# Expert down projection made token-major, so that the transposes go and the scatter uses four PSUM banks

A Trainium2 kernel in raw Bass, reviewed for correctness before it was run.

## The reference

~~~python
import math
import jax, jax.numpy as jnp
from jax import lax
import numpy as np
D_MODEL = 1024
BATCH = 1
SEQ = 256
DEPTH = 2
DEC_BATCH = 8
DEC_SEQ = 1
PAST_LEN = 2048
PAGE_SIZE = 128
D_CONV = D_MODEL // 2
DW_WIDTH = 31
N_HEADS = 4
HEAD_K = 128
HEAD_V = 128
QK_CONV = 4
CHUNK = 64
D_DELTA_K = N_HEADS * HEAD_K
D_DELTA_V = N_HEADS * HEAD_V
CONV_DIM = 2 * D_DELTA_K + D_DELTA_V
D_FF = ((8 * D_MODEL // 3 + 127) // 128) * 128
N_EXPERTS = 8
TOP_K = 2
D_FF_EXPERT = D_FF
N_DENSE = (DEPTH + 1) // 2
N_MOE = DEPTH // 2
EPS = 1e-6
OFF_GLU = 0
OFF_QKV = OFF_GLU + 2 * D_CONV
OFF_Z = OFF_QKV + CONV_DIM
OFF_A = OFF_Z + D_DELTA_V
OFF_B = OFF_A + N_HEADS
OFF_GATE_A = OFF_B + N_HEADS
OFF_GATE_B = OFF_GATE_A + D_MODEL
N_IN = OFF_GATE_B + D_MODEL
kernel_name = 'conformer_gated_deltanet_hybrid_step'
def _rmsnorm(x, g):
    xf = x.astype(jnp.float32)
    y = xf * lax.rsqrt(jnp.mean(xf * xf, axis=-1, keepdims=True) + EPS)
    return (y * g.astype(jnp.float32)).astype(x.dtype)
def _l2norm(t):
    return t * lax.rsqrt(jnp.sum(t * t, axis=-1, keepdims=True) + EPS)
def _causal_depthwise_conv(x, buf, w):
    xp = jnp.concatenate([buf.astype(x.dtype), x], axis=1)
    y = lax.conv_general_dilated(
        xp, w[:, None, :].astype(x.dtype), window_strides=(1,), padding='VALID',
        dimension_numbers=('NWC', 'WIO', 'NWC'), feature_group_count=x.shape[-1])
    new_buf = xp[:, xp.shape[1] - (w.shape[0] - 1):]
    return y, new_buf
def _gated_delta_rule(q, k, v, beta, g, S0):
    Bn, T, H, _ = q.shape
    C = min(CHUNK, T)
    pad = (-T) % C
    n = (T + pad) // C
    def blocks(t):
        t = jnp.pad(t, [(0, 0), (0, pad)] + [(0, 0)] * (t.ndim - 2))
        t = t.reshape((Bn, n, C) + t.shape[2:])
        return jnp.moveaxis(t, 3, 1)
    q, k, v, beta, g = blocks(q), blocks(k), blocks(v), blocks(beta), blocks(g)
    gc = jnp.cumsum(g, axis=-1)
    idx = jnp.arange(C)
    tril = idx[:, None] >= idx[None, :]
    strict = idx[:, None] > idx[None, :]
    diff = gc[..., :, None] - gc[..., None, :]
    L = jnp.where(tril, jnp.exp(jnp.where(tril, diff, 0.0)), 0.0)
    kb = k * beta[..., None]
    M = jnp.where(strict, jnp.einsum('bhnid,bhnjd->bhnij', kb, k) * L, 0.0)
    eye = jnp.eye(C, dtype=jnp.float32)
    Tm = lax.linalg.triangular_solve(eye + M, jnp.broadcast_to(eye, M.shape),
                                     left_side=True, lower=True, unit_diagonal=True)
    u = jnp.einsum('bhnij,bhnjv->bhniv', Tm, v * beta[..., None])
    w = jnp.einsum('bhnij,bhnjk->bhnik', Tm, kb * jnp.exp(gc)[..., None])
    a_intra = jnp.einsum('bhnik,bhnjk->bhnij', q, k) * L
    qg = q * jnp.exp(gc)[..., None]
    g_last = gc[..., -1]
    kd = k * jnp.exp(g_last[..., None] - gc)[..., None]
    dl = jnp.exp(g_last)
    xs = (jnp.moveaxis(u, 2, 0), jnp.moveaxis(w, 2, 0), jnp.moveaxis(a_intra, 2, 0),
          jnp.moveaxis(qg, 2, 0), jnp.moveaxis(kd, 2, 0), jnp.moveaxis(dl, 2, 0))
    def step(S, inp):
        u_c, w_c, a_c, qg_c, kd_c, dl_c = inp
        v_new = u_c - jnp.einsum('bhik,bhkv->bhiv', w_c, S)
        o = jnp.einsum('bhik,bhkv->bhiv', qg_c, S) + jnp.einsum('bhij,bhjv->bhiv', a_c, v_new)
        S = S * dl_c[..., None, None] + jnp.einsum('bhik,bhiv->bhkv', kd_c, v_new)
        return S, o
    S, o = lax.scan(step, S0, xs)
    o = jnp.transpose(o, (1, 0, 3, 2, 4)).reshape(Bn, n * C, H, o.shape[-1])[:, :T]
    return o, S
def _conformer_conv(glu, buf, dw_w, dw_b, ln_g, ln_b, w_out):
    u = glu[..., :D_CONV] * jax.nn.sigmoid(glu[..., D_CONV:])
    c, new_buf = _causal_depthwise_conv(u, buf, dw_w)
    c = (c + dw_b).astype(jnp.float32)
    mu = jnp.mean(c, axis=-1, keepdims=True)
    var = jnp.mean(jnp.square(c - mu), axis=-1, keepdims=True)
    c = (c - mu) * lax.rsqrt(var + EPS) * ln_g.astype(jnp.float32) + ln_b.astype(jnp.float32)
    c = jax.nn.silu(c).astype(glu.dtype)
    return c @ w_out, new_buf
def _gated_deltanet(qkv, z, a, b, conv_buf, S0, conv_w, a_log, dt_bias, o_norm_g, w_out):
    Bn, T, _ = qkv.shape
    f32 = jnp.float32
    c, new_buf = _causal_depthwise_conv(qkv, conv_buf, conv_w)
    c = jax.nn.silu(c.astype(f32))
    q = c[..., :D_DELTA_K].reshape(Bn, T, N_HEADS, HEAD_K)
    k = c[..., D_DELTA_K:2 * D_DELTA_K].reshape(Bn, T, N_HEADS, HEAD_K)
    v = c[..., 2 * D_DELTA_K:].reshape(Bn, T, N_HEADS, HEAD_V)
    q = _l2norm(q) * (HEAD_K ** -0.5)
    k = _l2norm(k)
    beta = jax.nn.sigmoid(b.astype(f32))
    g = -jnp.exp(a_log.astype(f32)) * jax.nn.softplus(a.astype(f32) + dt_bias.astype(f32))
    o, S = _gated_delta_rule(q, k, v, beta, g, S0.astype(f32))
    o = o * lax.rsqrt(jnp.mean(o * o, axis=-1, keepdims=True) + EPS) * o_norm_g.astype(f32)
    o = o * jax.nn.silu(z.astype(f32).reshape(Bn, T, N_HEADS, HEAD_V))
    y = o.reshape(Bn, T, D_DELTA_V).astype(qkv.dtype) @ w_out
    return y, new_buf, S.astype(S0.dtype)
def _swiglu(h, wg, wu, wd):
    return (jax.nn.silu(h @ wg) * (h @ wu)) @ wd
def _moe(h, router, wg, wu, wd):
    logits = jnp.einsum('btd,de->bte', h.astype(jnp.float32), router.astype(jnp.float32))
    top_v, top_i = lax.top_k(logits, TOP_K)
    probs = jax.nn.softmax(top_v, axis=-1)
    gates = jnp.sum(jax.nn.one_hot(top_i, N_EXPERTS, dtype=jnp.float32) * probs[..., None], axis=-2)
    y = jnp.zeros_like(h)
    for e in range(N_EXPERTS):
        y = y + gates[..., e:e + 1].astype(h.dtype) * _swiglu(h, wg[e], wu[e], wd[e])
    return y
def _trunk(x, S0, qkv0, dw0, P):
    news_S, news_q, news_d = [], [], []
    for l in range(DEPTH):
        h = _rmsnorm(x, P['norm1_g'][l])
        p = h @ P['w_in'][l]
        yA, dbuf = _conformer_conv(p[..., OFF_GLU:OFF_QKV], dw0[l], P['dw_w'][l], P['dw_b'][l],
                                   P['ln_g'][l], P['ln_b'][l], P['w_conv_out'][l])
        yB, qbuf, S = _gated_deltanet(p[..., OFF_QKV:OFF_Z], p[..., OFF_Z:OFF_A], p[..., OFF_A:OFF_B],
                                      p[..., OFF_B:OFF_GATE_A], qkv0[l], S0[l], P['qkv_conv_w'][l],
                                      P['a_log'][l], P['dt_bias'][l], P['o_norm_g'][l], P['w_delta_out'][l])
        merged = (jax.nn.sigmoid(p[..., OFF_GATE_A:OFF_GATE_B]) * yA
                  + jax.nn.sigmoid(p[..., OFF_GATE_B:N_IN]) * yB)
        x = x + merged @ P['w_o'][l]
        h2 = _rmsnorm(x, P['norm2_g'][l])
        i = l // 2
        if l % 2 == 0:
            x = x + _swiglu(h2, P['ffn_w_gate'][i], P['ffn_w_up'][i], P['ffn_w_down'][i])
        else:
            x = x + _moe(h2, P['router_w'][i], P['exp_w_gate'][i], P['exp_w_up'][i], P['exp_w_down'][i])
        news_S.append(S)
        news_q.append(qbuf)
        news_d.append(dbuf)
    y = _rmsnorm(x, P['final_norm_g'])
    return y, jnp.stack(news_S), jnp.stack(news_q), jnp.stack(news_d)
def setup_inputs(seed: int = 0) -> dict:
    key = jax.random.key(seed)
    ks = iter(jax.random.split(key, 40))
    def nrm(shape, scale):
        return scale * jax.random.normal(next(ks), shape, jnp.float32)
    x_prompt = nrm((BATCH, SEQ, D_MODEL), 1.0)
    x_sample = nrm((DEC_BATCH, DEC_SEQ, D_MODEL), 1.0)
    state_delta = nrm((DEPTH, DEC_BATCH, N_HEADS, HEAD_K, HEAD_V), 0.1)
    state_qkv_conv = nrm((DEPTH, DEC_BATCH, QK_CONV - 1, CONV_DIM), 1.0)
    state_dwconv = nrm((DEPTH, DEC_BATCH, DW_WIDTH - 1, D_CONV), 0.5)
    norm1_g = 1.0 + nrm((DEPTH, D_MODEL), 0.02)
    w_in = nrm((DEPTH, D_MODEL, N_IN), D_MODEL ** -0.5)
    qkv_conv_w = nrm((DEPTH, QK_CONV, CONV_DIM), QK_CONV ** -0.5)
    a_log = jnp.log(jax.random.uniform(next(ks), (DEPTH, N_HEADS), jnp.float32, 1.0, 16.0))
    dt = jnp.exp(jax.random.uniform(next(ks), (DEPTH, N_HEADS), jnp.float32,
                                    math.log(1e-3), math.log(1e-1)))
    dt_bias = dt + jnp.log(-jnp.expm1(-dt))
    o_norm_g = 1.0 + nrm((DEPTH, HEAD_V), 0.02)
    w_delta_out = nrm((DEPTH, D_DELTA_V, D_MODEL), D_DELTA_V ** -0.5)
    dw_w = nrm((DEPTH, DW_WIDTH, D_CONV), DW_WIDTH ** -0.5)
    dw_b = nrm((DEPTH, D_CONV), 0.02)
    ln_g = 1.0 + nrm((DEPTH, D_CONV), 0.02)
    ln_b = nrm((DEPTH, D_CONV), 0.02)
    w_conv_out = nrm((DEPTH, D_CONV, D_MODEL), D_CONV ** -0.5)
    w_o = nrm((DEPTH, D_MODEL, D_MODEL), D_MODEL ** -0.5)
    norm2_g = 1.0 + nrm((DEPTH, D_MODEL), 0.02)
    ffn_w_gate = nrm((N_DENSE, D_MODEL, D_FF), D_MODEL ** -0.5)
    ffn_w_up = nrm((N_DENSE, D_MODEL, D_FF), D_MODEL ** -0.5)
    ffn_w_down = nrm((N_DENSE, D_FF, D_MODEL), D_FF ** -0.5)
    router_w = nrm((N_MOE, D_MODEL, N_EXPERTS), D_MODEL ** -0.5)
    exp_w_gate = nrm((N_MOE, N_EXPERTS, D_MODEL, D_FF_EXPERT), D_MODEL ** -0.5)
    exp_w_up = nrm((N_MOE, N_EXPERTS, D_MODEL, D_FF_EXPERT), D_MODEL ** -0.5)
    exp_w_down = nrm((N_MOE, N_EXPERTS, D_FF_EXPERT, D_MODEL), D_FF_EXPERT ** -0.5)
    final_norm_g = 1.0 + nrm((D_MODEL,), 0.02)
    return {'x_prompt': x_prompt, 'x_sample': x_sample, 'state_delta': state_delta,
            'state_qkv_conv': state_qkv_conv, 'state_dwconv': state_dwconv,
            'norm1_g': norm1_g, 'w_in': w_in, 'qkv_conv_w': qkv_conv_w, 'a_log': a_log,
            'dt_bias': dt_bias, 'o_norm_g': o_norm_g, 'w_delta_out': w_delta_out,
            'dw_w': dw_w, 'dw_b': dw_b, 'ln_g': ln_g, 'ln_b': ln_b, 'w_conv_out': w_conv_out,
            'w_o': w_o, 'norm2_g': norm2_g, 'ffn_w_gate': ffn_w_gate, 'ffn_w_up': ffn_w_up,
            'ffn_w_down': ffn_w_down, 'router_w': router_w, 'exp_w_gate': exp_w_gate,
            'exp_w_up': exp_w_up, 'exp_w_down': exp_w_down, 'final_norm_g': final_norm_g}
def reference(x_prompt, x_sample, state_delta, state_qkv_conv, state_dwconv,
              norm1_g, w_in, qkv_conv_w, a_log, dt_bias, o_norm_g, w_delta_out,
              dw_w, dw_b, ln_g, ln_b, w_conv_out, w_o, norm2_g,
              ffn_w_gate, ffn_w_up, ffn_w_down, router_w, exp_w_gate, exp_w_up, exp_w_down,
              final_norm_g):
    P = dict(norm1_g=norm1_g, w_in=w_in, qkv_conv_w=qkv_conv_w, a_log=a_log, dt_bias=dt_bias,
             o_norm_g=o_norm_g, w_delta_out=w_delta_out, dw_w=dw_w, dw_b=dw_b, ln_g=ln_g,
             ln_b=ln_b, w_conv_out=w_conv_out, w_o=w_o, norm2_g=norm2_g,
             ffn_w_gate=ffn_w_gate, ffn_w_up=ffn_w_up, ffn_w_down=ffn_w_down,
             router_w=router_w, exp_w_gate=exp_w_gate, exp_w_up=exp_w_up,
             exp_w_down=exp_w_down, final_norm_g=final_norm_g)
    nb = x_prompt.shape[0]
    S0_p = jnp.zeros((DEPTH, nb, N_HEADS, HEAD_K, HEAD_V), state_delta.dtype)
    q0_p = jnp.zeros((DEPTH, nb, QK_CONV - 1, CONV_DIM), state_qkv_conv.dtype)
    d0_p = jnp.zeros((DEPTH, nb, DW_WIDTH - 1, D_CONV), state_dwconv.dtype)
    y_prompt, S_p, q_p, d_p = _trunk(x_prompt, S0_p, q0_p, d0_p, P)
    y_sample, S_s, q_s, d_s = _trunk(x_sample, state_delta, state_qkv_conv, state_dwconv, P)
    return (y_prompt, y_sample, S_p, q_p, d_p, S_s, q_s, d_s)
_drawn_inputs = setup_inputs
def setup_inputs(seed=0):
    import zlib
    import numpy as np
    out = dict(_drawn_inputs(seed))
    spreads = {}
    factors = {}
    for name, (base, spread) in spreads.items():
        noise = np.random.default_rng([zlib.crc32(name.encode()), seed]).standard_normal(out[name].shape)
        drawn = base * np.exp(spread * noise) if base else spread * noise
        out[name] = __import__('jax').numpy.asarray(drawn.astype(out[name].dtype))
    for name, factor in factors.items():
        out[name] = (out[name] * factor).astype(out[name].dtype)
    return out
~~~

## The kernel before

This version passed the check below.

Parts that the change does not touch are left out, as marked.

~~~python
from contextlib import ExitStack
import numpy as np
import concourse.bass as bass
from concourse import mybir
ALU = mybir.AluOpType
ACT = mybir.ActivationFunctionType
F32 = mybir.dt.float32
AX_X = mybir.AxisListType.X
P = 128
D = 1024
KD = D // P
TP = 256
NB = 8
T = TP + NB
NC = TP // P
H = 4
U = NC * H
DEPTH = 2
DW = 31
QW = 4
CT = 4
QT = 12
FT = 22
NE = 8
EPS = 1e-6
N_PROJ = 40
GLU0, GATE0 = 16, 24
N_MIX = 8
N_WO = 8
N_FFN = 66
N_LAYER = N_PROJ + N_MIX + N_WO
RING = 22
LEVELS = 7
CAP = 96
MAX_JOBS = (2 * T + NE * (CAP - 1)) // CAP + 1
SAMPLE_ROW = P - NB
def first_position(section):
    return {"mix0": 0, "ffn": 3 * RING, "mix1": 6 * RING, "experts": 9 * RING}[section]
def build(nc, a, o):
    ctx = ExitStack()
    with ctx:
        def sb(name, shape, dt=F32):
            return ctx.enter_context(nc.sbuf_tensor(name, [P] + list(shape), dt))
        def sem(name):
            return ctx.enter_context(nc.semaphore(name))
# ... lines 46 to 63 left out
        psum = ctx.enter_context(nc.psum_tensor("psum", [P, 8, 512], F32))
        def pair(b):
            return psum[:, b:b + 2, :].rearrange("p b (u i) -> p (b u) i", i=P)
        def units(w):
            return work[:, w, :].rearrange("p (u i) -> p u i", i=P)
        pads = work[:, 3:7, :].rearrange("p a b -> p (a b)")
        q_pad = pads[:, 0:QT * (QW - 1 + TP)].rearrange("p (t n) -> p t n", t=QT)
        q_win = pads[:, QT * (QW - 1 + TP):QT * (QW - 1 + TP + NB * QW)].rearrange(
            "p (t b n) -> p t b n", t=QT, b=NB)
        sq_qk = gs[:, 0:2 * H, :]
        act_all = work[:, 0:6, :].rearrange("p a b -> p (a b)")[:, 0:FT * T].rearrange("p (f t) -> p f t", t=T)
        silu_g = work[:, 6, 0:3 * T].rearrange("p (r t) -> p r t", t=T)
        h_tok = gs[:, :, :].rearrange("p k t -> p (k t)")[:, 0:3 * D].rearrange("p (m d) -> p m d", m=3)
        act_job = work[:, 0:3, :].rearrange("p a b -> p (a b)")[:, 0:FT * CAP].rearrange("p (f s) -> p f s", s=CAP)
        h_job = work[:, 3, 0:KD * CAP].rearrange("p (k s) -> p k s", s=CAP)
        y_job = work[:, 4, 0:KD * CAP].rearrange("p (k s) -> p k s", s=CAP)
        y_tok = work[0:CAP, 5, :]
        silu_job = work[:, 6, 0:3 * CAP].rearrange("p (r s) -> p r s", s=CAP)
        put = work[0:CAP, 7, 0:T]
        put_2 = work[0:CAP, 7, T:2 * T]
        take = work[:, 8, 0:3 * CAP].rearrange("p (m s) -> p m s", m=3)
        rows4 = c[:, :, :]
        sq = gs[:, 0:KD, :]
        def glu_gate(j):
            return work[:, 8, (j % 2) * T:(j % 2 + 1) * T]
        vmask = work[:, 0:4, :].rearrange("p a (u d) -> p (a u) d", d=P)
        at = {}
        pos = 0
        for name, n in PARAMS:
            at[name] = pos
            pos += n
# ... lines 95 to 137 left out
        jobs = ctx.enter_context(nc.sbuf_tensor("jobs", [P, MAX_JOBS + 1], mybir.dt.int32))
# ... lines 139 to 209 left out
        down_taken = sem("down_taken")
        router_mm = sem("router_mm")
        gates_exp_in = sem("gates_exp_in")
        gates_exp = sem("gates_exp")
        h_tr = sem("h_tr")
        h_tok_done = sem("h_tok_done")
        chosen = sem("chosen")
        ranks_mm = sem("ranks_mm")
        jobs_done = sem("jobs_done")
        take_done = sem("take_done")
        rows_rhs = sem("rows_rhs")
        rows_mm = sem("rows_mm")
        rows_done = sem("rows_done")
        gather_mm = sem("gather_mm")
        h_job_done = sem("h_job_done")
        y_taken = sem("y_taken")
        y_tr = sem("y_tr")
        y_tok_done = sem("y_tok_done")
        put_done = sem("put_done")
        scatter_mm = sem("scatter_mm")
        put_step = sem("put_step")
        s0_loaded = sem("s0_loaded")
        y_done = sem("y_done")
        state_out = sem("state_out")
        final_out = sem("final_out")
        dve_step = sem("dve_step")
        rows_sum = sem("rows_sum")
        rows_rms = sem("rows_rms")
        rows_recip = sem("rows_recip")
        rows_spread = sem("rows_spread")
        ordinal = {}
        n = 0
# ... lines 242 to 250 left out
        def _(sp):
            def load_static(section, i, src):
                p = first_position(section) + i
                before = [q for q in ordinal if q < p and q % RING == p % RING]
                if before:
                    sp.wait_ge(units_used, ordinal[max(before)] + 1)
                sp.dma_start(ring[:, p % RING, :, :].rearrange("p k n -> p (k n)"), src).then_inc(slot_loaded[p % RING], 16)
            def load_rest(section, revolutions, src, base):
                with sp.Fori(1, revolutions) as r:
                    for s in range(RING):
                        sp.wait_ge(units_used, r * RING + (base + s + 1 - RING))
                        sp.dma_start(ring[:, s, :, :].rearrange("p k n -> p (k n)"),
                                     src[bass.ds(r * RING + s, 1), :, :].rearrange("a p n -> p (a n)")
                                     ).then_inc(slot_loaded[s], 16)
            sp.dma_start(xT[:, :, :].rearrange("p k t -> p (k t)"), a["xT"]).then_inc(x_loaded, 16)
            sp.dma_start(consts[:, :, :].rearrange("p k t -> p (k t)"), a["consts"]).then_inc(consts_loaded, 16)
            sp.dma_start(prm[:, :], a["params"]).then_inc(consts_loaded, 16)
# ... lines 268 to 276 left out
            def load_expert(expert, job, first_revolution):
                with sp.Fori(first_revolution, N_FFN // RING) as r:
                    for s in range(RING):
                        sp.wait_ge(units_used, job * N_FFN + r * RING + (base_ord["experts"] + s + 1 - RING))
                        sp.dma_start(ring[:, s, :, :].rearrange("p k n -> p (k n)"),
                                     a["w_exp"][bass.ds(expert * N_FFN + r * RING + s, 1), :, :].rearrange("a p n -> p (a n)")
                                     ).then_inc(slot_loaded[s], 16)
            load_expert(0, 0, 1)
            sp.wait_ge(jobs_done, 1)
# ... lines 286 to 290 left out
        def _(pool):
# ... lines 292 to 295 left out
            for l in range(DEPTH):
                if l:
                    pool.wait_ge(merged_done, KD * l)
                    pool.wait_ge(state_out, 16 * 6 * l)
                    pool.wait_ge(down_taken, KD * l)
                nc.gpsimd.memset(u_pad[:, :, 0:DW - 1], 0.0).then_inc(zeros_set, 1)
                nc.gpsimd.memset(q_pad[:, :, 0:QW - 1], 0.0).then_inc(zeros_set, 1)
                pool.dma_start(early[:, n_pad:n_pad + CT * NB * DW], a["dw_win"][l]).then_inc(dw_loaded, 16)
                pool.dma_start(q_win.rearrange("p t b n -> p (t b n)"), a["qkv_win"][l]).then_inc(states_loaded, 16)
                if l == 0:
                    pool.dma_start(level_masks[:, :, :].rearrange("p k t -> p (k t)"), a["level_masks"]).then_inc(masks_loaded, 16)
                pool.wait_ge(exp_big, 3 * l + 2)
                nc.gpsimd.tensor_tensor(units(1), units(1), triu.rearrange("p (a i) -> p a i", a=1).broadcast_to([P, U, P]), ALU.mult)
# ... lines 309 to 345 left out
        def _(act):
            A = nc.scalar.activation
# ... lines 348 to 360 left out
            for l in range(DEPTH):
# ... lines 362 to 369 left out
                def evac_qkv(t):
                    act.wait_ge(units_used, base_ord[f"mix{l}"] + t + 1)
                    if t == 0:
                        act.wait_ge(states_loaded, 16 * (l + 1))
                        act.wait_ge(zeros_set, 2 * l + 2)
                    A(q_pad[:, t, QW - 1:QW - 1 + TP], psum[:, t % 4, 0:TP], ACT.Copy)
                    A(q_win[:, t, :, QW - 1], psum[:, t % 4, TP:T], ACT.Copy).then_inc(act_evac, 1)
                for t in range(3):
                    evac_qkv(t)
# ... lines 379 to 402 left out
                for t in range(H):
                    act.wait_ge(units_used, base_ord[f"mix{l}"] + QT + t + 1)
                    A(zs[:, t, :], psum[:, t % 4, 0:T], ACT.Silu).then_inc(act_evac, 1)
                    if t == 0:
# ... lines 407 to 410 left out
                for j in range(CT):
                    act.wait_ge(units_used, base_ord[f"mix{l}"] + GLU0 + 2 * j + 2)
                    if j >= 2:
                        act.wait_ge(glu_done, CT * l + j - 1)
                    A(glu_gate(j), psum[:, (GLU0 + 2 * j + 1) % 4, 0:T], ACT.Sigmoid).then_inc(glu_sig, 1)
                def gates(n0, n1):
                    for t in range(n0, n1):
                        act.wait_ge(units_used, base_ord[f"mix{l}"] + GATE0 + t + 1)
                        A(gs[:, t, :], psum[:, (GATE0 + t) % 4, 0:T], ACT.Sigmoid).then_inc(act_evac, 1)
                n = 0
                for v in range(1, LEVELS):
                    act.wait_ge(b_mm, (LEVELS - 1) * l + v)
                    if v == 1:
                        act.wait_ge(glu_done, CT * (l + 1))
                    A(units(8), pair(4), ACT.Copy).then_inc(b_taken, 1)
                    gates(n, n + 1 + v % 2)
                    n += 1 + v % 2
                gates(9, 10)
                act.wait_ge(w_mm, l + 1)
                A(units(8), pair(4), ACT.Copy).then_inc(w_taken, 1)
                gates(10, 13)
                for j in range(CT):
                    act.wait_ge(ln_cen, CT * l + j + 1)
                    A(work[:, 4 + j, 512:512 + T], c[:, j, :], ACT.Square).then_inc(ln_sq, 1)
                act.wait_ge(os_taken, 2 * l + 2)
                act.wait_ge(samp_vn, 2 * l + 2)
                for h in range(H):
                    A(work[:, 4 + h, 0:T], qkv[:, 8 + h, :], ACT.Square).then_inc(o_squares, 1)
                gates(13, 14)
                act.wait_ge(ln_var, l + 1)
# ... lines 441 to 450 left out
                if l == 0:
                    with act.Fori(0, 2) as half:
                        for j in range(FT // 2):
                            f = half * (FT // 2) + j
                            act.wait_ge(units_used, f * 2 + (base_ord["ffn"] + 1))
                            if j == 0:
                                act.wait_ge(act_done, f)
                            elif j >= 3:
                                act.wait_ge(act_done, f - 2)
                            A(silu_g[:, j % 3, :], psum[:, 2 * (j % 3), 0:T], ACT.Silu).then_inc(silu_done, 1)
                else:
                    for m in range(3):
                        act.wait_ge(h_tr, m + 1)
                        A(h_tok[:, m, :], psum[:, (0, 2, 6)[m]:(0, 2, 6)[m] + 2, :].rearrange("p b n -> p (b n)"), ACT.Copy).then_inc(h_tok_done, 1)
                    act.wait_ge(gates_exp_in, 1)
                    A(rt[:, 3, 0:3], rt[:, 2, 0:3], ACT.Exp).then_inc(gates_exp, 1)
                    def gathered(job):
                        act.wait_ge(gather_mm, job + 1)
                        A(work[:, 3, 0:KD * CAP].rearrange("p (b n) -> p b n", b=2), psum[:, 0:2, 0:4 * CAP], ACT.Copy).then_inc(h_job_done, 1)
                    gathered(0)
                    act.wait_ge(jobs_done, 1)
                    n_jobs = act.value_load(jobs[0:1, MAX_JOBS:MAX_JOBS + 1], min_val=2, max_val=MAX_JOBS)
                    with act.Fori(0, n_jobs) as job:
                        with act.Fori(0, 2) as half:
                            for j in range(FT // 2):
                                act.wait_ge(units_used, job * N_FFN + half * FT + (base_ord["experts"] + 2 * j + 1))
                                f = job * FT + half * (FT // 2) + j
                                if j == 0:
                                    act.wait_ge(act_done, f + FT)
                                elif j >= 3:
                                    act.wait_ge(act_done, f + (FT - 2))
                                A(silu_job[:, j % 3, :], psum[:, 2 * (j % 3), 0:CAP], ACT.Silu).then_inc(silu_done, 1)
                        for t in range(KD):
                            if t % 4 == 3:
                                act.wait_ge(units_used, job * N_FFN + (base_ord["experts"] + 2 * FT + (t + 1) * FT // KD))
                            else:
                                act.wait_ge(down_done, job * 6 + (6 + t + 1 - t // 4))
                            A(y_job[:, t, :], psum[:, 6 + t % 2, 0:CAP], ACT.Copy).then_inc(y_taken, 1)
                        gathered(job + 1)
                        act.wait_ge(y_tr, job + 1)
                        A(y_tok, psum[0:CAP, 2:4, :].rearrange("p b n -> p (b n)"), ACT.Copy).then_inc(y_tok_done, 1)
                    act.wait_ge(down_taken, n_jobs * KD + KD)
            model_squares(2 * DEPTH)
            model_rms(2 * DEPTH)
        @block.vector
        def _(dve):
            V = nc.vector
            def q_prod(t):
                return rows32[:, t % 4 // 2, 32 * (t % 2):32 * (t % 2) + 32].rearrange("p (b n) -> p b n", b=NB)
            dve_n = [0]
            def settle(ins):
                dve_n[0] += 1
                ins.then_inc(dve_step, 1)
                dve.wait_ge(dve_step, dve_n[0])
            def model_norm(l2, g_name, g_at, out, done):
                dve.wait_ge(rms_done, l2 + 1)
                settle(V.reciprocal(rstd[:, :], rstd[:, :]))
                for k in range(KD):
                    V.scalar_tensor_tensor(out[:, k, :], xT[:, k, :], par(g_name, g_at + k), rstd[:, :], ALU.mult, ALU.mult).then_inc(done, 1)
            dve.wait_ge(consts_loaded, 32)
            dve.wait_ge(x_loaded, 16)
            for l in range(DEPTH):
# ... lines 513 to 537 left out
                settle(V.tensor_scalar(work[:, 2, :], work[:, 1, :], 0.0, None, ALU.max))
                V.tensor_scalar(work[:, 1, :], work[:, 1, :], 0.0, None, ALU.min).then_inc(l_args, 1)
                dve.wait_ge(exp_small, 2 * l + 2)
                settle(V.scalar_tensor_tensor(nbeg, beta[:, 0:U], -1.0, egc, ALU.mult, ALU.mult))
# ... lines 542 to 578 left out
                for i in range(2):
                    dve.wait_ge(rows_spread, 3 * l + i + 1)
                    group = qkv[:, i * H:(i + 1) * H, :]
                    V.scalar_tensor_tensor(group, group, float(P) ** -0.5 if i == 0 else 1.0, psum[:, 4:8, 0:T], ALU.mult, ALU.mult).then_inc(qk_normed, 1)
                    glu(i)
                dve.wait_ge(qk_normed, 2 * l + 2)
# ... lines 585 to 683 left out
                for t in range(KD):
                    dve.wait_ge(units_used, base_ord[f"mix{l}"] + N_PROJ + N_MIX + t + 1)
                    V.tensor_tensor(xT[:, t, :], xT[:, t, :], psum[:, t % 4, 0:T], ALU.add).then_inc(x_done, 1)
                dve.wait_ge(x_done, KD * (l + 1))
                model_norm(2 * l + 1, "norm2", l * KD, hT, h_done)
                if l == 0:
                    with dve.Fori(0, 2) as half:
                        for j in range(FT // 2):
                            f = half * (FT // 2) + j
                            dve.wait_ge(silu_done, f + 1)
                            dve.wait_ge(units_used, f * 2 + (base_ord["ffn"] + 2))
                            V.tensor_tensor(act_all[:, bass.ds(f, 1), :].rearrange("p a t -> p (a t)"), silu_g[:, j % 3, :],
                                            psum[:, 2 * (j % 3) + 1, 0:T], ALU.mult).then_inc(act_done, 1)
                    for t in range(KD):
                        if t % 4 == 3:
                            dve.wait_ge(units_used, base_ord["ffn"] + 2 * FT + (t + 1) * FT // KD)
                        else:
                            dve.wait_ge(down_done, t + 1 - t // 4)
                        if t >= 1:
                            dve.wait_ge(down_taken, t)
                        V.tensor_tensor(xT[:, t, :], xT[:, t, :], psum[:, 6 + t % 2, 0:T], ALU.add).then_inc(down_taken, 1)
                    dve.wait_ge(down_taken, KD)
                else:
                    dve.wait_ge(router_mm, 1)
# ... lines 708 to 775 left out
                    with dve.Fori(0, n_jobs) as job:
                        with dve.Fori(0, 2) as half:
                            for j in range(FT // 2):
                                f = half * (FT // 2) + j
                                dve.wait_ge(silu_done, job * FT + f + (FT + 1))
                                dve.wait_ge(units_used, job * N_FFN + half * FT + (base_ord["experts"] + 2 * j + 2))
                                V.tensor_tensor(act_job[:, bass.ds(f, 1), :].rearrange("p a t -> p (a t)"), silu_job[:, j % 3, :],
                                                psum[:, 2 * (j % 3) + 1, 0:CAP], ALU.mult).then_inc(act_done, 1)
                        slot_c = slot_no[0:CAP, :]
                        V.scalar_tensor_tensor(put, rows4[0:CAP, 0, :], slot_c, rows4[0:CAP, 2, :], ALU.is_equal, ALU.mult)
                        V.scalar_tensor_tensor(put_2, rows4[0:CAP, 1, :], slot_c, rows4[0:CAP, 3, :], ALU.is_equal, ALU.mult).then_inc(put_step, 1)
                        dve.wait_ge(put_step, job * 4 + 1)
                        V.tensor_tensor(put, put, put_2, ALU.add).then_inc(put_done, 1)
                        V.tensor_scalar(slot_no[:, :], slot_no[:, :], float(CAP), None, ALU.add).then_inc(put_step, 1)
                        dve.wait_ge(put_step, job * 4 + 2)
                        V.tensor_scalar(slots, slots, float(-CAP), None, ALU.add).then_inc(put_step, 1)
                        dve.wait_ge(put_step, job * 4 + 3)
                        for m in range(3):
                            ins = V.tensor_scalar(take[:, m, :], par("slot_row", 0, CAP), slots[:, m:m + 1], None, ALU.is_equal)
                        ins.then_inc(put_step, 1)
                        dve.wait_ge(put_step, job * 4 + 4)
                        for m in range(3):
                            ins = V.scalar_tensor_tensor(take[:, m, :], par("slot_row", 0, CAP), slots[:, 3 + m:4 + m], take[:, m, :],
                                                         ALU.is_equal, ALU.add)
                        ins.then_inc(take_done, 1)
                        for t in range(KD):
                            dve.wait_ge(scatter_mm, job * KD + (t + 1))
                            V.tensor_tensor(xT[:, t, :], xT[:, t, :], psum[:, 4 + t % 2, 0:T], ALU.add).then_inc(down_taken, 1)
                    dve.wait_ge(down_taken, n_jobs * KD + KD)
            model_norm(2 * DEPTH, "final", 0, hT, y_done)
        @block.tensor
        def _(pe):
            M = nc.tensor.matmul
            def arrived(section, i):
                p = first_position(section) + i
                pe.wait_ge(slot_loaded[p % RING], 16 * (uses_before(p) + 1))
                return ring[:, p % RING, :, :]
            def model_sums(l2):
                for k in range(KD):
                    pe.wait_ge(squares_done, KD * l2 + k + 1)
                    last = M(psum[:, 5, 0:T], ones, sq[:, k, :], start=(k == 0), stop=(k == KD - 1))
                last.then_inc(sums_done, 1)
            pe.wait_ge(consts_loaded, 32)
            for l in range(DEPTH):
                section = f"mix{l}"
                model_sums(2 * l)
                def project(*tiles):
                    for t in tiles:
# ... lines 824 to 830 left out
                        for k in range(KD):
                            last = M(psum[:, t % 4, 0:T], w[:, k, :], hT[:, k, :], start=(k == 0), stop=(k == KD - 1))
                        last.then_inc(units_used, 1)
                for m, t0 in enumerate((0, P, T - P)):
                    for k in range(KD):
# ... lines 836 to 845 left out
                M(psum[:, 4, 40:48], ones, g_tok[:, 0:U], start=True, stop=True)
                M(psum[:, 4, 64:128], ones, samp_rhs, start=True, stop=True).then_inc(g_rows, 1)
                project(*range(3, GLU0 + 1))
                pick = par("pick", 0, 15)
# ... lines 850 to 957 left out
                nc.tensor.transpose(psum[0:32, 7, 128:256], vn_s, ident)
                nc.tensor.transpose(psum[0:32, 7, 256:384], k_s, ident).then_inc(samp_tr, 1)
                project(36)
                pe.wait_ge(samp_rows, l + 1)
# ... lines 962 to 972 left out
                for g in range(8):
                    if g >= 2:
                        pe.wait_ge(outer_taken, 8 * l + g - 1)
                    M(psum[:, 4 + g % 2, :], rows32[0:32, 1, :], vmask[0:32, 4 * g:4 * g + 4, :].rearrange("p u d -> p (u d)"),
                      start=True, stop=True).then_inc(outer_mm, 1)
                project(38)
                pe.wait_ge(outer_taken, 8 * (l + 1))
# ... lines 980 to 986 left out
                for t in range(KD):
# ... lines 988 to 992 left out
                    for h in range(H):
                        last = M(psum[:, 2 * (t % 2) + 1, 0:T], w[:, CT + h, :], qkv[:, 8 + h, :], start=(h == 0), stop=(h == H - 1))
                    last.then_inc(units_used, 1)
                pe.wait_ge(merged_done, KD * (l + 1))
                for t in range(KD):
# ... lines 998 to 1000 left out
                    for k in range(KD):
                        last = M(psum[:, t % 4, 0:T], w[:, k, :], hT[:, k, :], start=(k == 0), stop=(k == KD - 1))
                    last.then_inc(units_used, 1)
                model_sums(2 * l + 1)
                if l == 0:
                    n0 = [uses_before(first_position("ffn") + s) for s in range(RING)]
                    pe.wait_ge(h_done, 2 * KD)
                    for half in range(2):
                        for j in range(FT // 2):
                            n_act = half * (FT // 2) + j
                            if n_act >= 3:
                                pe.wait_ge(act_done, n_act - (1 if j < 2 else 2))
                            for i in range(2):
                                pe.wait_ge(slot_loaded[2 * j + i], 16 * (n0[2 * j + i] + half + 1))
                                for k in range(KD):
                                    last = M(psum[:, 2 * (j % 3) + i, 0:T], ring[:, 2 * j + i, k, :], hT[:, k, :], start=(k == 0), stop=(k == KD - 1))
                                last.then_inc(units_used, 1)
                    for i in range(KD * FT):
                        t, f = divmod(i, FT)
                        s = i // KD
                        if i % KD == 0:
                            pe.wait_ge(slot_loaded[s], 16 * (n0[s] + 3))
                        if i == 0:
                            pe.wait_ge(act_done, FT)
                        if f == 0 and t >= 2:
                            pe.wait_ge(down_taken, t - 1)
                        last = M(psum[:, 6 + t % 2, 0:T], ring[:, s, i % KD, :], act_all[:, f, :], start=(f == 0), stop=(f == FT - 1))
                        if i % KD == KD - 1:
                            last.then_inc(units_used, 1)
                        elif f == FT - 1:
                            last.then_inc(down_done, 1)
                else:
                    n0 = [uses_before(first_position("experts") + s) for s in range(RING)]
# ... lines 1034 to 1059 left out
                        last.then_inc(gather_mm, 1)
                    pe.wait_ge(h_tok_done, 3)
                    gather(0)
                    pe.wait_ge(rows_rhs, 1)
                    for b in range(3):
                        last = M(psum[:, 2 + b, :], ones, work[:, 0:2, :].rearrange("p a b -> p (a b)")[:, b * 512:(b + 1) * 512], start=True, stop=True)
                    last.then_inc(rows_mm, 1)
                    pe.wait_ge(rows_done, 1)
                    pe.wait_ge(jobs_done, 1)
                    n_jobs = pe.value_load(jobs[0:1, MAX_JOBS:MAX_JOBS + 1], min_val=2, max_val=MAX_JOBS)
                    with pe.Fori(0, n_jobs) as job:
                        with pe.Fori(0, 2) as half:
                            for j in range(FT // 2):
                                if j == 0:
                                    pe.wait_ge(h_job_done, job + 1)
                                elif j == 2:
                                    pe.wait_ge(down_taken, job * KD + KD)
                                pe.wait_ge(act_done, job * FT + half * (FT // 2) + (FT + j - (1 if j < 2 else 2)))
                                for i in range(2):
                                    pe.wait_ge(slot_loaded[2 * j + i], job * 48 + half * 16 + 16 * (n0[2 * j + i] + 1))
                                    for k in range(KD):
                                        last = M(psum[:, 2 * (j % 3) + i, 0:CAP], ring[:, 2 * j + i, k, :], h_job[:, k, :],
                                                 start=(k == 0), stop=(k == KD - 1))
                                    last.then_inc(units_used, 1)
                        pe.wait_ge(act_done, job * FT + 2 * FT)
                        for i in range(KD * FT):
                            t, f = divmod(i, FT)
                            s = i // KD
                            if i % KD == 0:
                                pe.wait_ge(slot_loaded[s], job * 48 + 16 * (n0[s] + 3))
                            if f == 0 and t >= 2:
                                pe.wait_ge(y_taken, job * KD + (t - 1))
                            last = M(psum[:, 6 + t % 2, 0:CAP], ring[:, s, i % KD, :], act_job[:, f, :], start=(f == 0), stop=(f == FT - 1))
                            if i % KD == KD - 1:
                                last.then_inc(units_used, 1)
                            elif f == FT - 1:
                                last.then_inc(down_done, 1)
                        gather(job + 1)
                        pe.wait_ge(y_taken, job * KD + KD)
                        for t in range(KD):
                            last = nc.tensor.transpose(psum[0:CAP, 2 + t // 4, t % 4 * P:(t % 4 + 1) * P], y_job[:, t, :], ident)
                        last.then_inc(y_tr, 1)
                        pe.wait_ge(y_tok_done, job + 1)
                        pe.wait_ge(put_done, job + 1)
                        for t in range(KD):
                            if t >= 2:
                                pe.wait_ge(down_taken, job * KD + (KD + t - 1))
                            M(psum[:, 4 + t % 2, 0:T], y_tok[:, t * P:(t + 1) * P], put, start=True, stop=True).then_inc(scatter_mm, 1)
                    pe.wait_ge(down_taken, n_jobs * KD + KD)
            model_sums(2 * DEPTH)
PARAMS = [("norm1", DEPTH * KD), ("norm2", DEPTH * KD), ("final", KD), ("o_g", DEPTH), ("dw_b", DEPTH * CT),
          ("ln_g", DEPTH * CT), ("ln_b", DEPTH * CT), ("dw_w", DEPTH * CT * DW), ("qk_w", DEPTH * QT * QW),
          ("a_log", DEPTH * H), ("dt_bias", DEPTH * H), ("w_ab", DEPTH * KD * 8), ("router", KD * NE),
          ("samp_mask", NB), ("iota", 24), ("eps", 1), ("pick", 15),
          ("keep", 3 * NE), ("drop", 6), ("slot_row", CAP), ("slot_col", 1), ("job_no", MAX_JOBS * NE)]
def kernel(x_prompt, x_sample, state_delta, state_qkv_conv, state_dwconv, norm1_g, w_in, qkv_conv_w,
           a_log, dt_bias, o_norm_g, w_delta_out, dw_w, dw_b, ln_g, ln_b, w_conv_out, w_o, norm2_g,
           ffn_w_gate, ffn_w_up, ffn_w_down, router_w, exp_w_gate, exp_w_up, exp_w_down, final_norm_g):
    import concourse.bacc as bacc
    from concourse.bass_utils import run_bass_kernel_spmd
    n = lambda x: np.ascontiguousarray(np.asarray(x))
    L, F = DEPTH, np.float32
    def feat(x):
        x = n(x)
        lead = tuple(range(x.ndim - 1))
        y = x.reshape(x.shape[:-1] + (x.shape[-1] // P, P))
        return y.transpose((y.ndim - 1, y.ndim - 2) + lead)
    def by_layer(x):
        return n(x).reshape(L, -1, P).transpose(2, 0, 1).reshape(P, -1)
    def out_tiles(w):
        w = n(w)
        return w.reshape(w.shape[0] // P, P, w.shape[1] // P, P).transpose(2, 1, 0, 3).reshape(w.shape[1] // P, P, -1)
    def ffn_units(wg, wu, wd):
        gu = np.stack([out_tiles(wg), out_tiles(wu)], 1).reshape(2 * FT, P, KD * P)
        blocks = n(wd).reshape(FT, P, KD, P).transpose(2, 0, 1, 3).reshape(FT, KD, P, P)
        return np.concatenate([gu, blocks.transpose(0, 2, 1, 3).reshape(FT, P, KD * P)])
    w_in = n(w_in)
    w_mixer = np.empty((L, N_LAYER, P, KD * P), F)
    for l in range(L):
        t = out_tiles(w_in[l, :, 0:3072])
        w_mixer[l, 0:16], w_mixer[l, 16:24:2], w_mixer[l, 17:24:2] = t[8:24], t[0:4], t[4:8]
        w_mixer[l, 24:40] = out_tiles(w_in[l, :, 3080:])
        w_mixer[l, 40:48] = np.concatenate([out_tiles(w_conv_out[l]), out_tiles(w_delta_out[l])], 2)
        w_mixer[l, 48:56] = out_tiles(w_o[l])
    w_exp = np.concatenate([ffn_units(exp_w_gate[0][e], exp_w_up[0][e], exp_w_down[0][e]) for e in range(NE)])
    everywhere = lambda x: np.broadcast_to(n(x).reshape(1, -1), (P, n(x).size))
    real = (np.arange(P)[:, None] >= SAMPLE_ROW) | (np.arange(3)[None] < 2)
    packed = {
        "norm1": by_layer(norm1_g), "norm2": by_layer(norm2_g), "final": n(final_norm_g).reshape(KD, P).T,
        "o_g": n(o_norm_g).T, "dw_b": by_layer(dw_b), "ln_g": by_layer(ln_g), "ln_b": by_layer(ln_b),
        "dw_w": n(dw_w).reshape(L, DW, CT, P).transpose(3, 0, 2, 1).reshape(P, -1),
        "qk_w": n(qkv_conv_w).reshape(L, QW, QT, P).transpose(3, 0, 2, 1).reshape(P, -1),
        "a_log": everywhere(a_log), "dt_bias": everywhere(dt_bias),
        "w_ab": w_in[:, :, 3072:3080].reshape(L, KD, P, 8).transpose(2, 0, 1, 3).reshape(P, -1),
        "router": n(router_w)[0].reshape(KD, P, NE).transpose(1, 0, 2).reshape(P, -1),
        "samp_mask": (np.arange(P)[:, None] == SAMPLE_ROW + np.arange(NB)[None]).astype(F),
        "keep": np.repeat(real, NE, 1).astype(F), "drop": np.tile(np.where(real, 0.0, -1e6), (1, 2)).astype(F),
        "slot_row": np.broadcast_to(np.arange(CAP).astype(F)[None], (P, CAP)), "slot_col": np.arange(P).astype(F)[:, None],
        "job_no": np.broadcast_to(np.repeat(np.arange(MAX_JOBS), NE).astype(F)[None], (P, MAX_JOBS * NE)),
        "pick": np.broadcast_to((np.arange(15) == 7).astype(F)[None], (P, 15)),
        "eps": np.full((P, 1), EPS, F),
        "iota": np.broadcast_to(np.tile(np.arange(NE), 3).astype(F)[None], (P, 3 * NE)),
    }
    i, j = np.arange(P)[:, None], np.arange(P)[None]
    masks = [i == j, i >= 0 * j, j >= i, j > i]
    level_masks = []
    for v in range(LEVELS):
        b = 1 << v
        level_masks.append((i // (2 * b) == j // (2 * b)) & (i // b % 2 == 1) & (j // b % 2 == 0))
    x_all = np.concatenate([n(x_prompt)[0], n(x_sample)[:, 0]], 0)
    def window(state, taps):
        s = n(state)
        w = np.zeros((L, P, s.shape[-1] // P, NB, taps), F)
        w[..., :-1] = s.reshape(L, NB, taps - 1, -1, P).transpose(0, 4, 3, 1, 2)
        return w.reshape(L, P, -1)
    arrays = {
        "xT": feat(x_all).reshape(P, -1), "params": np.concatenate([packed[k] for k, _ in PARAMS], 1),
        "consts": np.stack(masks, 1).astype(F).reshape(P, -1), "w_mixer": w_mixer,
        "level_masks": np.stack(level_masks, 1).astype(mybir.dt.np(mybir.dt.bfloat16)).reshape(P, -1), "w_ffn": ffn_units(ffn_w_gate[0], ffn_w_up[0], ffn_w_down[0]), "w_exp": w_exp,
        "s0": n(state_delta).transpose(0, 3, 1, 2, 4).reshape(L, P, -1),
        "dw_win": window(state_dwconv, DW), "qkv_win": window(state_qkv_conv, QW),
    }
    outs = {"yT": (P, KD * T), "sp": (L, P, H * P), "ss": (L, P, NB * H * P), "dwp": (L, P, CT, DW - 1),
            "dws": (L, P, CT * NB * DW), "qkp": (L, P, QT, QW - 1), "qks": (L, P, QT * NB * QW)}
    nc = bacc.Bacc("TRN2", target_bir_lowering=False, num_devices=1)
    ins = {}
    for name, value in arrays.items():
        arrays[name] = np.ascontiguousarray(value)
        ins[name] = nc.dram_tensor("in_" + name, value.shape, mybir.dt.from_np(arrays[name].dtype), kind="ExternalInput").ap()
    o = {name: nc.dram_tensor("out_" + name, shape, F32, kind="ExternalOutput").ap() for name, shape in outs.items()}
    build(nc, ins, o)
    r = run_bass_kernel_spmd(nc, [{"in_" + k: v for k, v in arrays.items()}], core_ids=[0]).results[0]
    g = {name: np.asarray(r["out_" + name]) for name in outs}
    y = g["yT"].reshape(P, KD, T).transpose(2, 1, 0).reshape(T, D)
# ... lines 1194 to 1204 left out
~~~

## The change

The expert down projection takes the activation block as the stationary operand and a 512-column strip of the down weights as the moving one. Each job then yields its output with slots on partitions and features along the free axis, in PSUM banks 6 and 7. One ScalarE copy per job replaces eight small copies, eight PE transposes and a further copy. The down matmuls begin before the last three activations are ready, and the scatter rotates through banks 2 to 5. Expert down weights are packed on the host as plain row blocks, and the dense layer keeps its old packing.

~~~diff
--- before.py
+++ after.py
@@ -75,9 +75,8 @@
         silu_g = work[:, 6, 0:3 * T].rearrange("p (r t) -> p r t", t=T)
         h_tok = gs[:, :, :].rearrange("p k t -> p (k t)")[:, 0:3 * D].rearrange("p (m d) -> p m d", m=3)
         act_job = work[:, 0:3, :].rearrange("p a b -> p (a b)")[:, 0:FT * CAP].rearrange("p (f s) -> p f s", s=CAP)
         h_job = work[:, 3, 0:KD * CAP].rearrange("p (k s) -> p k s", s=CAP)
-        y_job = work[:, 4, 0:KD * CAP].rearrange("p (k s) -> p k s", s=CAP)
         y_tok = work[0:CAP, 5, :]
         silu_job = work[:, 6, 0:3 * CAP].rearrange("p (r s) -> p r s", s=CAP)
         put = work[0:CAP, 7, 0:T]
         put_2 = work[0:CAP, 7, T:2 * T]
@@ -221,10 +220,8 @@
         rows_mm = sem("rows_mm")
         rows_done = sem("rows_done")
         gather_mm = sem("gather_mm")
         h_job_done = sem("h_job_done")
-        y_taken = sem("y_taken")
-        y_tr = sem("y_tr")
         y_tok_done = sem("y_tok_done")
         put_done = sem("put_done")
         scatter_mm = sem("scatter_mm")
         put_step = sem("put_step")
@@ -479,17 +476,11 @@
                                     act.wait_ge(act_done, f + FT)
                                 elif j >= 3:
                                     act.wait_ge(act_done, f + (FT - 2))
                                 A(silu_job[:, j % 3, :], psum[:, 2 * (j % 3), 0:CAP], ACT.Silu).then_inc(silu_done, 1)
-                        for t in range(KD):
-                            if t % 4 == 3:
-                                act.wait_ge(units_used, job * N_FFN + (base_ord["experts"] + 2 * FT + (t + 1) * FT // KD))
-                            else:
-                                act.wait_ge(down_done, job * 6 + (6 + t + 1 - t // 4))
-                            A(y_job[:, t, :], psum[:, 6 + t % 2, 0:CAP], ACT.Copy).then_inc(y_taken, 1)
+                        act.wait_ge(units_used, job * N_FFN + (base_ord["experts"] + N_FFN))
+                        A(y_tok, psum[0:CAP, 6:8, :].rearrange("p b n -> p (b n)"), ACT.Copy).then_inc(y_tok_done, 1)
                         gathered(job + 1)
-                        act.wait_ge(y_tr, job + 1)
-                        A(y_tok, psum[0:CAP, 2:4, :].rearrange("p b n -> p (b n)"), ACT.Copy).then_inc(y_tok_done, 1)
                     act.wait_ge(down_taken, n_jobs * KD + KD)
             model_squares(2 * DEPTH)
             model_rms(2 * DEPTH)
         @block.vector
@@ -799,9 +790,9 @@
                                                          ALU.is_equal, ALU.add)
                         ins.then_inc(take_done, 1)
                         for t in range(KD):
                             dve.wait_ge(scatter_mm, job * KD + (t + 1))
-                            V.tensor_tensor(xT[:, t, :], xT[:, t, :], psum[:, 4 + t % 2, 0:T], ALU.add).then_inc(down_taken, 1)
+                            V.tensor_tensor(xT[:, t, :], xT[:, t, :], psum[:, 2 + t % 4, 0:T], ALU.add).then_inc(down_taken, 1)
                     dve.wait_ge(down_taken, n_jobs * KD + KD)
             model_norm(2 * DEPTH, "final", 0, hT, y_done)
         @block.tensor
         def _(pe):
@@ -1071,41 +1062,35 @@
                         with pe.Fori(0, 2) as half:
                             for j in range(FT // 2):
                                 if j == 0:
                                     pe.wait_ge(h_job_done, job + 1)
-                                elif j == 2:
-                                    pe.wait_ge(down_taken, job * KD + KD)
+                                elif j <= 2:
+                                    pe.wait_ge(down_taken, job * KD + (KD - 2 * (2 - j)))
                                 pe.wait_ge(act_done, job * FT + half * (FT // 2) + (FT + j - (1 if j < 2 else 2)))
                                 for i in range(2):
                                     pe.wait_ge(slot_loaded[2 * j + i], job * 48 + half * 16 + 16 * (n0[2 * j + i] + 1))
                                     for k in range(KD):
                                         last = M(psum[:, 2 * (j % 3) + i, 0:CAP], ring[:, 2 * j + i, k, :], h_job[:, k, :],
                                                  start=(k == 0), stop=(k == KD - 1))
                                     last.then_inc(units_used, 1)
-                        pe.wait_ge(act_done, job * FT + 2 * FT)
-                        for i in range(KD * FT):
-                            t, f = divmod(i, FT)
-                            s = i // KD
-                            if i % KD == 0:
-                                pe.wait_ge(slot_loaded[s], job * 48 + 16 * (n0[s] + 3))
-                            if f == 0 and t >= 2:
-                                pe.wait_ge(y_taken, job * KD + (t - 1))
-                            last = M(psum[:, 6 + t % 2, 0:CAP], ring[:, s, i % KD, :], act_job[:, f, :], start=(f == 0), stop=(f == FT - 1))
-                            if i % KD == KD - 1:
-                                last.then_inc(units_used, 1)
-                            elif f == FT - 1:
-                                last.then_inc(down_done, 1)
+                        for f in range(FT):
+                            s = f
+                            pe.wait_ge(slot_loaded[s], job * 48 + 16 * (n0[s] + 3))
+                            if f == 0:
+                                pe.wait_ge(act_done, job * FT + (2 * FT - 3))
+                            elif f >= FT - 3:
+                                pe.wait_ge(act_done, job * FT + (FT + f + 1))
+                            for i in range(2):
+                                last = M(psum[0:CAP, 6 + i, :], act_job[:, f, :], ring[:, s, 4 * i:4 * i + 4, :].rearrange("p k n -> p (k n)"),
+                                         start=(f == 0), stop=(f == FT - 1))
+                            last.then_inc(units_used, 1)
                         gather(job + 1)
-                        pe.wait_ge(y_taken, job * KD + KD)
-                        for t in range(KD):
-                            last = nc.tensor.transpose(psum[0:CAP, 2 + t // 4, t % 4 * P:(t % 4 + 1) * P], y_job[:, t, :], ident)
-                        last.then_inc(y_tr, 1)
                         pe.wait_ge(y_tok_done, job + 1)
                         pe.wait_ge(put_done, job + 1)
                         for t in range(KD):
-                            if t >= 2:
-                                pe.wait_ge(down_taken, job * KD + (KD + t - 1))
-                            M(psum[:, 4 + t % 2, 0:T], y_tok[:, t * P:(t + 1) * P], put, start=True, stop=True).then_inc(scatter_mm, 1)
+                            if t >= 4:
+                                pe.wait_ge(down_taken, job * KD + (KD + t - 3))
+                            M(psum[:, 2 + t % 4, 0:T], y_tok[:, t * P:(t + 1) * P], put, start=True, stop=True).then_inc(scatter_mm, 1)
                     pe.wait_ge(down_taken, n_jobs * KD + KD)
             model_sums(2 * DEPTH)
 PARAMS = [("norm1", DEPTH * KD), ("norm2", DEPTH * KD), ("final", KD), ("o_g", DEPTH), ("dw_b", DEPTH * CT),
           ("ln_g", DEPTH * CT), ("ln_b", DEPTH * CT), ("dw_w", DEPTH * CT * DW), ("qk_w", DEPTH * QT * QW),
@@ -1128,10 +1113,12 @@
         return n(x).reshape(L, -1, P).transpose(2, 0, 1).reshape(P, -1)
     def out_tiles(w):
         w = n(w)
         return w.reshape(w.shape[0] // P, P, w.shape[1] // P, P).transpose(2, 1, 0, 3).reshape(w.shape[1] // P, P, -1)
-    def ffn_units(wg, wu, wd):
+    def ffn_units(wg, wu, wd, by_output):
         gu = np.stack([out_tiles(wg), out_tiles(wu)], 1).reshape(2 * FT, P, KD * P)
+        if not by_output:
+            return np.concatenate([gu, n(wd).reshape(FT, P, D)])
         blocks = n(wd).reshape(FT, P, KD, P).transpose(2, 0, 1, 3).reshape(FT, KD, P, P)
         return np.concatenate([gu, blocks.transpose(0, 2, 1, 3).reshape(FT, P, KD * P)])
     w_in = n(w_in)
     w_mixer = np.empty((L, N_LAYER, P, KD * P), F)
@@ -1140,9 +1127,9 @@
         w_mixer[l, 0:16], w_mixer[l, 16:24:2], w_mixer[l, 17:24:2] = t[8:24], t[0:4], t[4:8]
         w_mixer[l, 24:40] = out_tiles(w_in[l, :, 3080:])
         w_mixer[l, 40:48] = np.concatenate([out_tiles(w_conv_out[l]), out_tiles(w_delta_out[l])], 2)
         w_mixer[l, 48:56] = out_tiles(w_o[l])
-    w_exp = np.concatenate([ffn_units(exp_w_gate[0][e], exp_w_up[0][e], exp_w_down[0][e]) for e in range(NE)])
+    w_exp = np.concatenate([ffn_units(exp_w_gate[0][e], exp_w_up[0][e], exp_w_down[0][e], False) for e in range(NE)])
     everywhere = lambda x: np.broadcast_to(n(x).reshape(1, -1), (P, n(x).size))
     real = (np.arange(P)[:, None] >= SAMPLE_ROW) | (np.arange(3)[None] < 2)
     packed = {
         "norm1": by_layer(norm1_g), "norm2": by_layer(norm2_g), "final": n(final_norm_g).reshape(KD, P).T,
@@ -1174,9 +1161,9 @@
         return w.reshape(L, P, -1)
     arrays = {
         "xT": feat(x_all).reshape(P, -1), "params": np.concatenate([packed[k] for k, _ in PARAMS], 1),
         "consts": np.stack(masks, 1).astype(F).reshape(P, -1), "w_mixer": w_mixer,
-        "level_masks": np.stack(level_masks, 1).astype(mybir.dt.np(mybir.dt.bfloat16)).reshape(P, -1), "w_ffn": ffn_units(ffn_w_gate[0], ffn_w_up[0], ffn_w_down[0]), "w_exp": w_exp,
+        "level_masks": np.stack(level_masks, 1).astype(mybir.dt.np(mybir.dt.bfloat16)).reshape(P, -1), "w_ffn": ffn_units(ffn_w_gate[0], ffn_w_up[0], ffn_w_down[0], True), "w_exp": w_exp,
         "s0": n(state_delta).transpose(0, 3, 1, 2, 4).reshape(L, P, -1),
         "dw_win": window(state_dwconv, DW), "qkv_win": window(state_qkv_conv, QW),
     }
     outs = {"yT": (P, KD * T), "sp": (L, P, H * P), "ss": (L, P, NB * H * P), "dwp": (L, P, CT, DW - 1),
~~~

## The check

The check is the build for the chip, then a run in the instruction-level simulator with its race detector on. The run must end, and the outputs must be finite and agree with the reference within bounds. The ways it can end:

A. it passes
B. a data race: two accesses to the same memory (SBUF, PSUM or DRAM) that nothing orders, a PSUM bank conflict among them
C. a semaphore race: a wait that different increments can meet, or an increment or clear that is not ordered with a wait and can change what the wait sees
D. deadlock or hang: instructions wait on each other for ever, whether the build finds the cycle, the simulator stops, or the run times out
E. NaN or inf turns up in an output or on the way
F. wrong values: finite, but they differ from the reference by more than the check allows
G. a read of memory that was never written or still holds another tile's data, or an access out of bounds
H. the build refuses the kernel: no space, an operand or instruction that the hardware rules do not allow, or a check of the builder such as low-precision accumulation
I. the chip stops the program with an error

## The review, before the run

**Layout.** `n(wd).reshape(FT, P, D)` puts row `f*128+p` of the down weights on partition p of unit 44+f. Slot `s = f` therefore holds feature block f. `ring[:, s, 4*i:4*i+4, :]` is output columns 512i to 512i+511. With `act_job[:, f, :]` as [128, 96] stationary, the output is [96, 512] fp32, exactly one bank. Flattening `psum[0:CAP, 6:8, :]` gives the 1024 columns in the order that `y_tok[:, t * P:(t + 1) * P]` expects. `w_ffn` passes `True`, so layer 0 still gets the packing its unchanged loop reads.

**Accumulation.** The two interleaved groups sit in different banks, and each starts at f = 0 and stops at f = 21. The Trainium skill's PSUM page limits the clearing of the first matmul to its own bank, so neither group disturbs the other.

**Activations against the early start.** `act_done` enters job `job` at FT + job·FT. The wait at f = 0 is `job * FT + (2 * FT - 3)`, which means 19 activations, blocks 0 to 18. Blocks 19, 20 and 21 wait for `FT + f + 1`, which is their own completion. Meanwhile VectorE writes later 384-byte slices of `act_job` and reads banks 1, 3 and 5, while PE writes banks 6 and 7. The f = 21 wait equals the old full wait, so `gather(job + 1)` still finds banks 0 and 1 drained.

**Units and ring.** There is one `units_used` increment per f, on the second matmul. That makes 44 + 22 = 66 = `N_FFN` per job, as before. The slot wait `job*48 + 16*(n0[s]+3)` is the third load of the job. The SP reload waits are untouched.

**Banks 6 and 7.** ScalarE reads them after `units_used` reaches base + 66(job+1). PE waits `y_tok_done >= job+1` before the scatter, and so before the next job's down matmuls. In job 0, the earlier use for `h_tok` is closed by `pe.wait_ge(h_tok_done, 3)`. Earlier VectorE work precedes the `act_done` increments on which the down stage depends.

**`y_tok`.** ScalarE overwrites it only after this job's units. These follow the previous job's scatter matmuls in PE order, and matmuls complete in program order.

**Scatter banks 2 to 5.** Before a job `down_taken` is KD + job·KD. Scatter t = 4 reuses bank 2 and waits for KD+1 within the job, which is the add of t = 0. The later t follow the same rule, and VectorE reads the same `2 + t % 4`. In the next job, j = 1 overwrites banks 2 and 3, last read by adds t = 4 and 5. Its wait `job*KD + 6` covers the first six adds of the previous job. j = 2 waits for all eight, covering banks 4 and 5. j = 0 uses banks 0 and 1, protected by `h_job_done`. For job 0 both new thresholds are already met by layer 0's eight increments, and the row sums in banks 2 to 4 are closed by `rows_done`.

**Deadlock.** ScalarE copies `y_tok`, then waits for `gather_mm`. PE issues the gather before it waits for `y_tok_done`. The gather needs `take`, which VectorE makes after the activations and before it waits for scatter. No cycle appears. The shown code has no use of `y_taken` or `y_tr` left, and `down_done` now belongs to layer 0 alone.

**Uninitialised data and numerics.** All 96 × 1024 outputs are written before the copy. Sums stay fp32 over the same products. Shapes match forms already built: 96 output partitions and N = 512.

The least trusted place is the overlap of PE reads of `act_job` with VectorE's register-indexed writes `bass.ds(f, 1)`. The actual slices are disjoint, so only a detector that widened the dynamic access would object.

Chances: A 90, B 4, C 1, D 1, E 0.5, F 2, G 0.5, H 1, I 0.
Forecast: A

## The result

The version passed the check.

## Why

The run passed, and no failing sibling is shown, so the account below is read from the code.

**PSUM banks 2 to 5 across jobs.** This is the riskiest place. The scatter used to rotate through banks 4 and 5; it now rotates through 2 to 5 with `psum[:, 2 + t % 4, 0:T]`, on PE and VectorE alike. Inside a job, t = 4 reuses bank 2 and waits for `job * KD + (KD + t - 3)`, which is KD + 1 for job 0. That is layer 0's eight increments plus the add of t = 0.

The next job's gate and up matmuls come back to these banks. At j = 1 they write banks 2 and 3, last read by adds 4 and 5. The new wait `job * KD + (KD - 2 * (2 - j))` gives 14 for job 1, which is 8 plus six adds. At j = 2 it gives 16, all eight adds.

Had the branch stayed `elif j == 2`, j = 1 would have had no such wait. The last scatter matmul's own wait covers only adds 0 to 3, and `act_done` says nothing about the scatter. Adds 4 and 5 would then be unordered against PE writes to banks 2 and 3.

**Early start of the down stage.** `act_done` stands at FT + job·FT when a job begins. The f = 0 wait, `job * FT + (2 * FT - 3)`, means 19 activations, blocks 0 to 18. Blocks 19 to 21 each wait for `FT + f + 1`, their own completion. Without those three waits, PE could read slices of `act_job` that VectorE had yet to write. The late activations cannot hang, since their gate and up matmuls precede the down loop in PE order.

**Banks 6 and 7.** ScalarE copies them once `units_used` reaches `base_ord["experts"] + N_FFN` plus 66 per earlier job. The increment is on the second matmul of each f, so 44 + 22 = 66 holds. PE passes `pe.wait_ge(y_tok_done, job + 1)` before the scatter, hence before the next job's down matmuls. Increments on both matmuls of an f would have given 88 per job and broken every count built on `N_FFN`, the ring reloads included.

**`y_tok`.** It has one buffer. ScalarE rewrites it only after this job's down units, which follow the previous job's scatter in PE order.

**Gather and copy order.** ScalarE copies `y_tok` before `gathered(job + 1)`. PE issues `gather(job + 1)` before waiting for `y_tok_done`. Neither wait needs the other engine's later step.

**Values.** Stationary `act_job[:, f, :]` is [128, 96], and the moving strip is [128, 512], so the output is [96, 512] in one bank. The moving rows must be rows f·128 to f·128 + 127 of the down weights, and `n(wd).reshape(FT, P, D)` packs exactly that. With the old block packing, unit f would hold eight blocks that all have different input indices: finite, wrong sums. The dense layer keeps the old loop and passes `True`.

**Not settled.** The number of jobs that the checked routing produced is not shown. Lines left out may hold other users of banks 6 and 7 before the first job; any on VectorE come before its first expert activation in that engine's own order, and the pass says that no race was found there. The variants with a wait or packing altered are not run. Any gain in speed is also not shown.

## On a chip

The Trainium skill's PSUM page says that two engines on one bank and quadrant at once raise an error and can give wrong data, so the bank handovers at j = 1 and j = 2 rest on the semaphore waits read above. Nothing shown reports a chip run, so accuracy and speed on the device stay open.

## The review in hindsight

The forecast was right. The deciding step was the count of adds for the scatter banks: "Its wait `job*KD + 6` covers the first six adds of the previous job", together with j = 2 waiting for all eight. The widened scatter meets the next job's gate and up matmuls there, and the review matched each bank with its last reader.

The count of 19 activations at f = 0, with the separate waits for blocks 19 to 21, and the 66 units per job closed the other two large risks by number.

One step was terse but right. For banks 6 and 7 before job 0 it wrote "Earlier VectorE work precedes the `act_done` increments on which the down stage depends", with no line named. One shown user is layer 0's add from `psum[:, 6 + t % 2, 0:T]`; others may lie in lines left out. All of them stand before the job loop in VectorE's order, and the f = 0 wait needs 19 increments from inside that loop, so the argument does not depend on which lines they are. `pe.wait_ge(h_tok_done, 3)` closes the ScalarE copy from those banks into `h_tok`. The pass agrees with it.

## What to carry to other kernels

When a rotation of PSUM banks is widened, list for each added bank the next writer outside the rotation, and check that its wait counts the last read of that bank; here j = 1 needed a wait that it did not need before. When a consumer starts before its producer has finished, check that each late block has its own threshold, with the counter's value at loop entry worked in. When matmul operands change roles, check the host packing, the number of increments per unit and every loop that still uses the old packing.
